# A change to a kernel

A Trainium2 kernel in raw Bass. Each change is traced through the code before it is run; then its result is given, and at the end why.

## The inputs

From the reference program:

~~~python
D_MODEL = 1024
BATCH = 1
SEQ = 256
DEPTH = 2
GRID_W = 64
CTX_LEN = 256
N_MIXERS = 2
N_A_LAYERS = (DEPTH + 1) // 2
N_B_LAYERS = DEPTH // 2
D_FF = 2816
N_MOD = 9
EPS = 1e-6
ROPE_BASE = 10000.0
Q_BLOCK = 128
NEG_INF = -1e30
A_HEADS = 8
A_HEAD_DIM = 64
A_V_DIM = 2 * A_HEAD_DIM
A_QKV_COLS = 3 * A_HEADS * A_V_DIM
A_WIDTH = A_HEADS * A_V_DIM
B_Q_HEADS = 16
B_KV_HEADS = 4
B_HEAD_DIM = 64
B_GROUP = B_Q_HEADS // B_KV_HEADS
B_QKV_COLS = (B_Q_HEADS + 2 * B_KV_HEADS) * B_HEAD_DIM
B_WIDTH = B_Q_HEADS * B_HEAD_DIM
WINDOW = 128
BAND_BLOCK = 128
DEPTH_2 = 1
N_HEADS_DIL = 6
N_HEADS_MOBA = 6
N_HEADS_MEM = 4
N_HEADS_MIX = N_HEADS_DIL + N_HEADS_MOBA + N_HEADS_MEM
HEAD_DIM = D_MODEL // N_HEADS_MIX
W_DIL = N_HEADS_DIL * HEAD_DIM
W_MOBA = N_HEADS_MOBA * HEAD_DIM
W_MEM = N_HEADS_MEM * HEAD_DIM
MIX_WIDTH = W_DIL + W_MOBA + W_MEM
IN_WIDTH = 3 * W_DIL + 3 * W_MOBA + W_MEM
DIL_CONFIGS = ((128, 1), (512, 4), (2048, 16))
MOBA_BLOCK = 256
MOBA_TOPK = 3
def setup_inputs(seed=0):
    out = dict(first_inputs(seed))
    for name, value in second_inputs(seed + 1).items():
        if name != "x":
            out[name + "_2"] = value
    return out
def setup_inputs(seed=0):
    import zlib
    import numpy as np
    out = dict(_drawn_inputs(seed))
    spreads = {}
    factors = {'a_q_gain': 2.822,
     'a_k_gain': 2.705,
     'b_q_gain': 7.103,
     'b_k_gain': 7.031,
     'b_sink': 8.0,
     'qg_dil_2': 5.651,
     'kg_dil_2': 5.344,
     'qg_moba_2': 5.583,
     'kg_moba_2': 5.316,
     'qg_mem_2': 4.609,
     'kg_mem_2': 4.853,
     'g_memtok_2': 3.481,
     'og_dil_2': 15.614,
     'og_moba_2': 15.169,
     'og_mem_2': 20.372,
     'g_ffn_2': 11.875}
    for name, (base, spread) in spreads.items():
        noise = np.random.default_rng([zlib.crc32(name.encode()), seed]).standard_normal(out[name].shape)
        drawn = base * np.exp(spread * noise) if base else spread * noise
        out[name] = jnp.asarray(drawn.astype(out[name].dtype))
    for name, factor in factors.items():
        out[name] = (out[name] * factor).astype(out[name].dtype)
    return out
~~~

## The kernel

This version passes the check below. Parts that the changes do not touch are left out, as marked.

~~~python
from contextlib import ExitStack
import concourse.bass as bass
from concourse import mybir
F32 = mybir.dt.float32
F32R = mybir.dt.float32r
F16 = mybir.dt.float16
U32 = mybir.dt.uint32
ACT = mybir.ActivationFunctionType
ALU = mybir.AluOpType
AX_X = mybir.AxisListType.X
P = 128
D = 1024
KC = D // P
NT = 256
HALVES = 2
FC = 22
WO_T = 3
R = 4
AHEAD = 3
# ... lines 20 to 27 left out
STRIP = 32
# ... lines 29 to 33 left out
BATCH_MAX = 10
SIDE_ADDS = 4 * ADA_TILES
C_AT = 2 * (BATCH_MAX - 1)
# ... lines 37 to 44 left out
EARLY_CHUNKS = ROUTE_CHUNKS + SPREAD_GROUPS
# ... lines 46 to 57 left out
def stream_plan():
    at, first = 0, {}
# ... lines 60 to 65 left out
        first[name] = at
# ... lines 67 to 78 left out
def ring_plan():
    at, first = 0, {}
# ... lines 81 to 86 left out
        first[name] = at
        at += n
    return first, at
RING, N_RING = ring_plan()
# ... lines 91 to 93 left out
def split_at(t):
    return t - max(0, min(t, ADA_TO) - ADA_FROM)
# ... lines 96 to 98 left out
def program(nc, w_stream, x_in, mem_in, small_in, const_in, rope_in, fan_in, mask_in, bias_in, sub_in, gelu_dram, out):
    with ExitStack() as ctx:
        def sb(name, shape, at, dt=F32):
            return nc.alloc_sbuf_tensor_at(name, shape, dt, offset=at)
        def sem(name):
            return ctx.enter_context(nc.semaphore(name))
# ... lines 105 to 107 left out
        w_hi = sb("w_hi", [P, R, D], base + 16 * KB, F32R)
        w_lo = sb("w_lo", [P, R, D], base + 32 * KB, F32R)
        X = sb("X", [P, HALVES, KC, NT], base + 48 * KB)
        H = sb("H", [P, HALVES, 2, KC, NT], base + 64 * KB, F32R)
# ... lines 112 to 115 left out
        act_hi = sb("act_hi", [P, FC, 2 * NT], arena, F32R)
        act_lo = sb("act_lo", [P, FC, 2 * NT], arena + 44 * KB, F32R)
# ... lines 118 to 144 left out
        stage_raw = sb("stage_raw", [P, 2, 512], scratch)
        stage_sq = sb("stage_sq", [P, 2, 512], scratch + 4 * KB)
        stage_rs = sb("stage_rs", [P, 2, 512], scratch + 8 * KB)
        stage_y = sb("stage_y", [P, 2, 512], scratch + 12 * KB)
# ... lines 149 to 186 left out
        bank = [ctx.enter_context(nc.psum_tensor(f"bank{n}", [P, 512], F32)) for n in range(8)]
        in_loaded = sem("in_loaded")
        x_loaded = sem("x_loaded")
        rows_ready = sem("rows_ready")
        turned = sem("turned")
        mod_stored = sem("mod_stored")
        cs_ready = sem("cs_ready")
        mod_ready = sem("mod_ready")
# ... lines 195 to 200 stand in the diff
        sq_ready = sem("sq_ready")
        x_squared = sem("x_squared")
        x_added = sem("x_added")
        x_summed = sem("x_summed")
        sq_used = sem("sq_used")
        x_sq_ready = sem("x_sq_ready")
# ... lines 207 to 223 left out
        silu_done = sem("silu_done")
# ... lines 225 to 244 left out
        def h_ap(kind, c, halves):
            return H[:, :, kind, c, :] if halves == "LC" else H[:, "LC".index(halves), kind, c, :]
# ... lines 247 to 261 left out
        for name, halves, groups, src, (scale, shift), summed in (
                ("pre0", "LC", whole, x_src("LC"), modulated(0, 0, 1), False),
                ("mix_a", "LC", whole, x_src("LC"), modulated(0, 3, 4), True),
                ("post0", "LC", whole, x_src("LC"), modulated(0, 6, 7), True),
                ("pre1", "LC", whole, x_src("LC"), modulated(1, 0, 1), True),
                ("mix_b", "LC", whole, x_src("LC"), modulated(1, 3, 4), True),
# ... lines 268 to 289 left out
        def piece_count(u, m, half=None):
# ... lines 291 to 308 left out
        def next_splits(stage, u, m):
            per = WO_T if stage[:2] == "wo" else 1
# ... lines 311 to 329 left out
        PROJ = {
# ... lines 331 to 371 left out
        STRIPS = {"wi0": bank[4], "pair_a": bank[5], "wi1": bank[4], "wi2": bank[4]}
# ... lines 373 to 385 left out
        def wi_steps(engine, f, step, unrolled=False):
            n, last = hosts(f), FC // 2
# ... lines 388 to 421 left out
        def _(sp):
            for to, src in ((small[:, :], small_in), (consts[:, :, :], const_in)):
                sp.dma_start(to, src).then_inc(in_loaded, 16)
# ... lines 425 to 429 left out
            def load_tile(stage, at, i=0):
# ... lines 431 to 434 left out
                if not isinstance(i, int):
                    if is_ada(t):
                        sp.wait_ge(tile_used, t + 1 - R + R * i)
                    else:
                        sp.wait_ge(lo_ready, split_at(t) + 1 - R + R * i)
                elif t >= R:
                    if is_ada(t - R):
                        sp.wait_ge(tile_used, t + 1 - R)
                    else:
                        sp.wait_ge(lo_ready, split_at(t - R) + 1)
# ... lines 445 to 499 left out
        def _(act):
            chain = [0]
            def link(ins):
                chain[0] += 1
                ins.then_inc(act_chain, 1)
                act.wait_ge(act_chain, chain[0])
            def split(t, i=0, per=0):
                if isinstance(i, int):
                    t, per = t + per * i, 0
# ... lines 509 to 511 left out
                act.wait_ge(raw_loaded[s], 16 * (t // R + 1) + 16 * (per // R) * i)
                if t >= R or per:
                    act.wait_ge(tile_used, t - R + 1 + per * i)
                nc.scalar.activation(w_hi[:, s, :], raw[:, s, :], ACT.Copy).then_inc(hi_ready, 1)
            def batch_out(host):
                if host[:2] == "wi":
                    act.wait_ge(part_summed, groups_before(int(host[2:]) + 1))
                else:
                    act.wait_ge(tile_used, ada_first(HOSTED[host][-1]) + ADA_TILES)
# ... lines 521 to 556 left out
            def norm(name, before={}):
# ... lines 558 to 577 left out
                if n["summed"]:
                    act.wait_ge(x_sums_ready, sums_before(n["update"]) + 1)
# ... lines 580 to 583 left out
                else:
                    at = 0
                    for g, (chunks, size) in enumerate(n["groups"]):
                        for c in chunks:
# ... lines 588 to 590 left out
                            nc.scalar.activation(cols(stage_sq[:, at % 2, :], hv), n["src"](c), ACT.Square,
# ... lines 592 to 604 left out
            def squares(update, m, halves):
                act.wait_ge(x_done, piece_count(update, m, halves[0]))
                if m >= 3:
                    act.wait_ge(acc_ready, acc_count(update, min(m - 2, added_rows(update)[-1])))
                src = X[:, :, m, :] if halves == "LC" else X[:, "LC".index(halves), m, :]
                to = squares_of(m)[:, half_cols(halves)]
                nc.scalar.activation(to.rearrange("p (a n) -> p a n", a=2) if halves == "LC" else to, src, ACT.Square,
                                     scale=D ** -0.5).then_inc(x_sq_ready, 1)
            def rows_out(update, m, tiles):
                halves, n = UPDATES[update]
# ... lines 615 to 617 left out
                squares(update, m, halves if m < KC - n else "L")
            def ffn(f, halves, update):
                w = width(halves)
                t0, t1 = RING[f"wi{f}"], RING[f"wo{f}"]
                if f == 0:
                    act.wait_ge(mem_loaded, 16)
                    ins = nc.scalar.activation(mem_squares[:, :, :], mem[:, :, :], ACT.Square, scale=D ** -0.5)
                    ins.then_inc(mem_sq, 1)
                link(nc.scalar.activation(tiny[:, 8:9], tiny[:, 0:1], ACT.Silu))
                def chunks(i, side, done):
                    for jj in range(2):
                        t = t0 + 2 * jj
# ... lines 630 to 638 stand in the diff
                                             ).then_inc(act_hi_ready, 1)
                    if f == 0 and isinstance(i, int) and i == 0:
                        act.wait_ge(mem_sums, 1)
                        nc.scalar.activation(mem_rs[:, :], bank[6][:, 0:NT], ACT.Sqrt, bias=tiny[:, 0:1]
                                             ).then_inc(mem_root, 1)
                        link(nc.scalar.activation(tiny[:, 8:9], tiny[:, 0:1], ACT.Silu))
                wi_steps(act, f, chunks)
                root_table()
                for m in range(KC):
                    rows_out(update, m, next_splits(f"wo{f}", update, m))
            def project(stage, early=None):
                tiles = PROJ[stage]
                t0 = RING[stage]
# ... lines 652 to 660 left out
                for k, t in enumerate(tiles):
                    w = width(t["halves"])
                    if stage != "qkv_b" or k + AHEAD < len(tiles):
                        split(t0 + k + AHEAD)
                    if early and k == len(tiles) - 1:
                        early(0)
                    act.wait_ge(tile_used, t0 + k + 1)
# ... lines 668 to 673 left out
                    ins = nc.scalar.activation(stage_raw[:, k % 2, 0:w], proj_bank(k)[:, 0:w], ACT.Copy)
# ... lines 675 to 690 left out
            def attend_a():
                def exps(u):
                    p, q = units_a[u]
                    lo, hi = unit_keys("pair_a", q)
# ... lines 695 to 702 left out
                def copies(u):
                    p, q = units_a[u]
                    lo, hi = unit_keys("pair_a", q)
# ... lines 706 to 727 left out
                last = len(units_a)
# ... lines 729 to 750 left out
            def attention(pair):
                plan = PAIRS[pair]
                units, per = plan["units"], plan["per"]
                def exps(u):
                    p, q = units[u]
                    lo, hi = unit_keys(pair, q)
# ... lines 757 to 768 left out
                def copies(u):
                    p, q = units[u]
                    lo, hi = unit_keys(pair, q)
# ... lines 772 to 858 left out
            nc.scalar.activation(H[:, 1, 0, :, :], mem[:, :, :], ACT.Copy).then_inc(mem_split, 1)
# ... lines 860 to 882 left out
            def gelu_out(i, q, first=False, at=0):
                act.wait_ge(tile_used, t0 + at + q + 1 + R * i)
# ... lines 885 to 931 left out
            def hi_of(c, b):
                act.wait_ge(of("peer", "w_ready"), c + 1)
                nc.scalar.activation(pw_hi[:, b, :], pw[:, b, :], ACT.Copy).then_inc(of("peer", "w_hi"), 1)
# ... lines 935 to 938 left out
            def early_v(i, q, last):
                if not (last and q == R - 1):
                    act.wait_ge(tile_used, t1 + q + R * i)
# ... lines 942 to 953 left out
            for b in range(2):
                split(t2 + b + AHEAD)
                act.wait_ge(tile_used, t2 + b + 1)
                gelu_of(EARLY_CHUNKS + b, b)
                hi_of(EARLY_CHUNKS + b, b)
            def two_chunks(i):
                for b in range(2):
# ... lines 961 to 963 left out
                    act.wait_ge(tile_used, t + 1 + 4 * i)
                    gelu_of(c, b)
                    split(t + 1 + AHEAD, i, 4)
                    act.wait_ge(tile_used, t + 2 + 4 * i)
# ... lines 968 to 971 left out
            act.wait_ge(tile_used, N_RING)
# ... lines 973 to 976 left out
        def _(dve):
            chain = [0]
            def link(ins):
                chain[0] += 1
                ins.then_inc(dve_chain, 1)
                dve.wait_ge(dve_chain, chain[0])
            def split(t, i=0, per=0):
                if isinstance(i, int):
                    t, per = t + per * i, 0
# ... lines 986 to 988 left out
                dve.wait_ge(hi_ready, split_at(t) + 1 + per * i)
                nc.vector.tensor_tensor(w_lo[:, s, :], raw[:, s, :], w_hi[:, s, :].bitcast(F32), ALU.subtract
                                        ).then_inc(lo_ready, 1)
            def batch_store(host):
# ... lines 993 to 996 left out
                src = STRIPS[host][:, 0:8 * n].rearrange("p (j n v) -> p n j v", j=4, v=2)
                nc.vector.tensor_tensor(to, src, added[:, :, :, None].to_broadcast([P, n, 4, 2]), ALU.add
                                        ).then_inc(mod_stored, 1)
            def start_store(b):
                dve.wait_ge(turned, b + 1)
                to, added = modulation(0, len(ADA_ORDER))
                src = bank[6 + b][:, 0:16].rearrange("p (j n v) -> p n j v", j=4, v=2)
# ... lines 1004 to 1008 left out
            def norm(name, after={}):
# ... lines 1010 to 1012 left out
                def low(c):
# ... lines 1014 to 1027 left out
                            ins = nc.vector.scalar_tensor_tensor(out=cols(z_buf(c), hv), in0=n["src"](c),
                                                                 scalar=n["scale"](c, 0), in1=cols(rs, hv),
                                                                 op0=ALU.mult, op1=ALU.mult)
                        else:
                            ins = nc.vector.tensor_tensor(cols(z_buf(c), hv), n["src"](c), cols(rs, hv), ALU.mult)
# ... lines 1033 to 1039 left out
            def norm_by_halves(name, split_next, rest_of_update):
# ... lines 1041 to 1049 left out
                def low(step):
# ... lines 1051 to 1053 left out
                    nc.vector.tensor_tensor(H[:, half, 1, c, :], stage_y[:, c % 2, half_cols("LC"[half])],
                                            H[:, half, 0, c, :].bitcast(F32), ALU.subtract).then_inc(hl_ready, 1)
# ... lines 1056 to 1060 left out
                low(0)
                split(split_next[-1])
                z(2)
                low(1)
                rest_of_update()
                z(3)
                low(2)
                z(4)
                low(3)
                z(5)
                low(4)
                turn_rs(1)
                for step in range(6, 2 * KC):
                    z(step)
                    low(step - 1)
                low(2 * KC - 1)
            def update(m, half, src, gate):
                return nc.vector.scalar_tensor_tensor(out=X[:, half, m, :], in0=src, scalar=gate, in1=X[:, half, m, :],
                                                      op0=ALU.mult, op1=ALU.add)
            def add_squares(u, m):
                dve.wait_ge(x_sq_ready, piece_count(u, m))
                w = width(UPDATES[u][0])
                nc.vector.tensor_tensor(stage_sq[:, 0, 0:w], stage_sq[:, 0, 0:w], squares_of(m)[:, 0:w], ALU.add
                                        ).then_inc(acc_ready, 1)
            def late_rows(stage, u, half, gate, per):
                for m in range(KC - late(u), KC):
                    if half == "L":
                        dve.wait_ge(half_done, late_count(u, m))
                    else:
                        dve.wait_ge(tile_used, RING[stage] + per * (m + 1))
                    update(m, "LC".index(half), late_bank(u, m, half)[:, half_cols(half)],
                           gate(m, "LC".index(half))).then_inc(x_done, 1)
            def rows_out(stage, u, gate, per):
                halves, n = UPDATES[u]
                for m in range(KC):
                    for t in next_splits(stage, u, m)[0]:
                        split(t)
                    if m - 1 in added_rows(u):
# ... lines 1099 to 1106 stand in the diff
            def ffn(f, layer, which, halves, up):
                w = width(halves)
                t0, t1 = RING[f"wi{f}"], RING[f"wo{f}"]
                def side_tile(j, n):
                    before = groups_before(f)
                    dve.wait_ge(side_loaded[n % 2], 16 * (2 * before + n // 2 + 1) + 32 * j)
                    for k in range(2):
                        for v in range(2):
                            add = 4 * n + 2 * k + v
                            src, scale = ada_side[:, n % 2, k * 512:(k + 1) * 512], cs[:, 2 * n + k, C_AT + v:C_AT + v + 1]
                            if add >= 2:
                                dve.wait_ge(side_added, SIDE_ADDS * before + add - 1 + SIDE_ADDS * j)
                                ins = nc.vector.scalar_tensor_tensor(out=part[:, v, :], in0=src, scalar=scale,
                                                                     in1=part[:, v, :], op0=ALU.mult, op1=ALU.add)
                            else:
                                if not (isinstance(j, int) and before + j == 0):
                                    dve.wait_ge(part_summed, before + j)
                                ins = nc.vector.tensor_scalar(part[:, v, :], src, scale, None, ALU.mult)
                            ins.then_inc(side_added, 1)
                def chunks(i, side, done):
                    for jj in range(2):
# ... lines 1128 to 1144 stand in the diff
                            side_tile(side, 2 * jj + 1)
                    if f == 0 and isinstance(i, int) and i == 0:
                        dve.wait_ge(mem_root, 1)
                        link(nc.vector.reciprocal(mem_rs[:, :], mem_rs[:, :]))
                        for c in range(KC):
                            ins = nc.vector.scalar_tensor_tensor(out=mem[:, c, :], in0=mem[:, c, :],
                                                                 scalar=sm("g_mem", c), in1=mem_rs[:, :],
# ... lines 1152 to 1169 left out
            def project(stage, early=None):
                tiles = PROJ[stage]
                t0 = RING[stage]
# ... lines 1173 to 1178 left out
                def scaled(k):
# ... lines 1180 to 1185 left out
                    to = stage_y[:, y % 2, 0:w] if t["rope"] else dest(t)
                    nc.vector.scalar_tensor_tensor(out=to, in0=stage_raw[:, k % 2, 0:w], scalar=sm(t["gain"]), in1=rs,
                                                   op0=ALU.mult, op1=ALU.mult).then_inc(of(stage, "y_ready"), 1)
                def second(k):
# ... lines 1190 to 1196 left out
                    src = bank[4 + z % 2][:, 0:w]
# ... lines 1198 to 1259 left out
            def attend_a():
                def maxima(u):
                    p, q = units_a[u]
                    lo, hi = unit_keys("pair_a", q)
# ... lines 1264 to 1271 left out
                def weigh(u):
                    p, q = units_a[u]
                    lo, hi = unit_keys("pair_a", q)
# ... lines 1275 to 1283 left out
                def o_squares(p):
                    dve.wait_ge(of("pair_a", "o_sq"), p + 1)
                    nc.vector.tensor_reduce(o_sums[:, p, :], stage_sq[:, p % 2, :].rearrange("p (q e) -> p q e", q=4),
                                            AX_X, ALU.add).then_inc(of("pair_a", "o_summed"), 1)
# ... lines 1288 to 1301 left out
                def low(c):
# ... lines 1303 to 1309 left out
                last = len(units_a)
# ... lines 1311 to 1342 left out
            def attention(pair):
                plan = PAIRS[pair]
                units, per = plan["units"], plan["per"]
                def maxima(u):
                    p, q = units[u]
                    lo, hi = unit_keys(pair, q)
# ... lines 1349 to 1356 left out
                    for c in range(2):
                        src = bank[2 * b + c][:, 0:n]
                        head = 2 * p + c
                        if pair == "pair_b":
                            add, least = mask[:, q, :], sm("sink", head)
                        else:
                            add = bias[:, head, q, :] if head < 12 else zeros[:, 0:NT]
# ... lines 1364 to 1371 left out
                def weigh(u):
                    p, q = units[u]
                    lo, hi = unit_keys(pair, q)
# ... lines 1375 to 1385 left out
                def low(p):
# ... lines 1387 to 1417 left out
            nc.vector.tensor_reduce(strip_sum[:, :], ident.rearrange("p (n w) -> p w n", w=STRIP)[:, 0:C_AT + 2, :], AX_X,
                                    ALU.add).then_inc(cs_ready, 1)
# ... lines 1420 to 1427 left out
            def first_norm():
# ... lines 1429 to 1440 left out
                def low(c):
# ... lines 1442 to 1526 left out
            def route_low(n):
                t = RING["peer"] + AHEAD + n
                if n == 0 or n - 1 not in own_lows:
                    dve.wait_ge(lo_ready, split_at(t))
# ... lines 1531 to 1595 left out
            dve.wait_ge(lo_ready, split_at(RING["peer"] + ROUTE_CHUNKS + AHEAD))
            def onehots(i, q, first):
# ... lines 1598 to 1601 left out
                for n in range(TOKENS_PER_GROUP):
                    nc.vector.tensor_scalar(spread2[:, q % 2, n, :], iota16[:, :], idx_T[:, 1, bass.ds(tok + n, 1)], None,
                                            ALU.is_equal)
                    for part in range(2):
                        gate = idx_T[:, 2, bass.ds(tok + n, 1)] if part == 0 else gate_lo[:, bass.ds(tok + n, 1)]
# ... lines 1607 to 1617 left out
            def weight(c, b, src):
                nc.vector.tensor_tensor(pw[:, b, :], src, G[:, c, :], ALU.mult).then_inc(of("peer", "w_ready"), 1)
            def weight_low(c, b):
                dve.wait_ge(of("peer", "w_hi"), c + 1)
                nc.vector.tensor_tensor(pw_lo[:, b, :], pw[:, b, :], pw_hi[:, b, :].bitcast(F32), ALU.subtract
                                        ).then_inc(of("peer", "w_lo"), 1)
# ... lines 1624 to 1656 left out
            dve.wait_ge(tile_used, N_RING)
# ... lines 1658 to 1660 left out
            for c in range(KC):
                dve.wait_ge(of("peer", "out_turned"), c - c % 2 + 2)
                nc.vector.tensor_tensor(X[:, 0, c, :], X[:, 0, c, :],
                                        bank[4 + c // 2][:, (c % 2) * NT:(c % 2 + 1) * NT], ALU.add).then_inc(of("peer", "out_ready"), 1)
        @block.gpsimd
        def _(pool):
            def norm_by_halves(name):
                n = NORMS[name]
                for step in range(2 * KC):
                    half, c = step // KC, step % KC
                    cut = half_cols("LC"[half])
# ... lines 1672 to 1674 left out
                    nc.gpsimd.tensor_scalar(stage_y[:, c % 2, cut], z_buf(c)[:, cut], n["scale"](c, half),
                                            n["shift"](c, half), ALU.mult, ALU.add).then_inc(y_ready, 1)
            def norm(name):
                n = NORMS[name]
                for c in range(KC):
# ... lines 1680 to 1682 left out
                    for b in range(len(n["halves"])):
                        half = "LC".index(n["halves"][b])
                        cut = slice(b * NT, (b + 1) * NT)
                        ins = nc.gpsimd.tensor_scalar(stage_y[:, c % 2, cut], z_buf(c)[:, cut], n["scale"](c, half),
                                                      n["shift"](c, half), ALU.mult, ALU.add)
                    ins.then_inc(y_ready, 1)
            def project(stage):
                for t in PROJ[stage]:
# ... lines 1691 to 1696 left out
                    nc.gpsimd.tensor_tensor(stage_z[:, 1, 0:w], stage_y[:, y % 2, 0:w], rope[:, 0, 0:w], ALU.mult
                                            ).then_inc(of(stage, "cos_ready"), 1)
            def low_parts(steps):
                for n in steps:
                    t = RING["peer"] + AHEAD + n
                    if n == steps[0]:
                        pool.wait_ge(lo_ready, split_at(t))
                    pool.wait_ge(hi_ready, split_at(t) + 1)
                    nc.gpsimd.tensor_tensor(w_lo[:, t % R, :], raw[:, t % R, :], w_hi[:, t % R, :].bitcast(F32),
                                            ALU.subtract).then_inc(lo_ready, 1)
            for name in ("mix_a", "qkv_a", "post0", "pre1", "mix_b", "qkv_b", "post1"):
# ... lines 1708 to 1719 left out
                           ).then_inc(of("peer", "iota_ready"), 1)
            for steps in POOL_LOWS:
                low_parts(steps)
        @block.tensor
        def _(pe):
            def passes(to, s, block_at, hi, lo, first, last):
                cut = slice(block_at * P, (block_at + 1) * P)
# ... lines 1727 to 1732 stand in the diff
                    ins = passes(to[:, 0:width(halves)], t % R, k, h_ap(0, k, halves), h_ap(1, k, halves),
                                 k == 0, k == KC - 1)
                ins.then_inc(tile_used, 1)
            def strips(to, n, tile, row, first):
                for k in range(2):
                    at = STRIP * ((2 * n + k) % 4)
                    ins = nc.tensor.matmul(to[at:at + STRIP, :], cs[:, 2 * n + k, C_AT - 2 * row:C_AT - 2 * row + STRIP],
                                           tile[:, k * 512:(k + 1) * 512], start=first and n < 2, stop=n >= 2, skip_group_check=True)
# ... lines 1741 to 1756 left out
            def side_sum(f, j):
                to, first = STRIPS[f"wi{f}"], 2 * BATCH_MAX - 1
                pe.wait_ge(side_added, SIDE_ADDS * (groups_before(f) + j + 1))
                for v in range(2):
                    for half in range(2):
                        at, cut = STRIP * (2 * v + half), slice(half * NT, (half + 1) * NT)
                        ins = nc.tensor.matmul(to[at:at + STRIP, cut], row_pick[:, first - 2 * j - v:first - 2 * j - v + STRIP],
                                               part[:, v, cut], start=j == 0, stop=j == hosts(f) - 1, skip_group_check=True)
# ... lines 1765 to 1768 left out
            def ada_product(pair, g, tiles):
# ... lines 1770 to 1773 left out
                for n in tiles:
                    strips(STRIPS[pair], n, raw[:, (ada_first(g) + n) % R, :], row, row == 0).then_inc(tile_used, 1)
# ... lines 1776 to 1786 left out
            def x_sums(update, half):
                direct = range(KC - max(1, late(update)), KC)
                cut = half_cols(half)
                pe.wait_ge(acc_ready, acc_count(update, added_rows(update)[-1]))
                nc.tensor.matmul(sums_bank(half)[:, cut], ones, stage_sq[:, 0, cut], start=True, stop=False,
                                 skip_group_check=True)
                for m in direct:
                    pe.wait_ge(x_sq_ready, piece_count(update, m, half[0]))
                    ins = nc.tensor.matmul(sums_bank(half)[:, cut], ones, squares_of(m)[:, cut], start=False,
                                           stop=m == KC - 1, skip_group_check=True)
                ins.then_inc(x_sums_ready, 1)
            def first_by_halves(name, targets, t0):
                n = NORMS[name]
                for step in range(2 * KC):
                    half, k = step // KC, step % KC
                    pe.wait_ge(hl_ready, n["chunk_at"] + step + 1)
                    for at, to in enumerate(targets):
                        if step == 0:
                            pe.wait_ge(lo_ready, split_at(t0 + at) + 1)
                        ins = passes(to[:, half_cols("LC"[half])], (t0 + at) % R, k, h_ap(0, k, "LC"[half]),
                                     h_ap(1, k, "LC"[half]), k == 0, k == KC - 1)
                        if step == 2 * KC - 1:
                            ins.then_inc(tile_used, 1)
                    if step == 1:
                        x_sums(n["update"], "C")
            def first_products(name, targets, t0, halves):
                if NORMS[name]["by_halves"]:
                    first_by_halves(name, targets, t0)
                    return
                pe.wait_ge(lo_ready, split_at(t0) + len(targets))
                if name in ("post1", "ffn_c"):
                    keep_warm(bank[3], 3)
                w = width(halves)
# ... lines 1820 to 1827 stand in the diff
                t0 = RING["wi0"]
                for k in chunks:
                    pe.wait_ge(hl_ready, k + 1)
                    for n in range(AHEAD):
                        if k == 0:
                            pe.wait_ge(lo_ready, split_at(t0 + n) + 1)
                        ins = passes(bank[n][:, :], (t0 + n) % R, k, h_ap(0, k, "LC"), h_ap(1, k, "LC"), k == 0, k == KC - 1)
                        if k == KC - 1:
                            ins.then_inc(tile_used, 1)
            def ffn(f, name, halves, update):
                w = width(halves)
                t0, t1 = RING[f"wi{f}"], RING[f"wo{f}"]
                def steps(i, side, done):
                    if isinstance(i, int) and i == 0:
                        if f:
                            first_products(name, bank[0:AHEAD], t0, halves)
                        else:
                            first_chunks(range(2, KC))
                        if f == 0:
                            pe.wait_ge(mem_sq, 1)
                            for c in range(KC):
# ... lines 1849 to 1858 stand in the diff
                            batch_turn(f"wi{f}")
                wi_steps(pe, f, steps, True)
                if f == 0:
                    pe.wait_ge(mem_root, 1)
                if hosts(f):
                    pe.wait_ge(mod_stored, BATCH[f"wi{f}"] + 1)
                def row(m, half, sums_at=None):
                    cut = half_cols(half)
                    whole_row = m < KC - late(update)
                    to = bank[4 + m % 4] if whole_row else late_bank(update, m, half)
                    for kk in range(WO_T):
                        t = t1 + WO_T * m + kk
                        pe.wait_ge(lo_ready, split_at(t) + 1)
# ... lines 1872 to 1878 stand in the diff
                            ins.then_inc(tile_used, 1)
                    if not whole_row and half == "L":
                        ins.then_inc(half_done, 1)
                rows(update, row)
            def rows(update, row):
                halves, n = UPDATES[update]
                for m in range(KC - n):
                    if m >= 4:
                        pe.wait_ge(x_done, piece_count(update, m - 4))
                    row(m, halves)
                for half in "LC" if n else ():
                    for m in range(KC - n, KC):
                        pe.wait_ge(x_done, piece_count(update, m - 4 if half == "L" else 4 + m - (KC - n)))
                        row(m, half, 3 if half == "C" and m == KC - n else None)
                if not n:
                    x_sums(update, halves)
            def project(stage, name=None, early=None):
                tiles = PROJ[stage]
                t0 = RING[stage]
                if name:
                    first_products(name, [proj_bank(k) for k in range(AHEAD)], t0, tiles[0]["halves"])
                def tile_product(k):
# ... lines 1901 to 1906 left out
                    product(proj_bank(k), t0 + k, tiles[k]["halves"])
# ... lines 1908 to 1968 left out
            def attend_a():
                last = PROJ["qkv_a"][-1]
                pe.wait_ge(of("qkv_a", "y_ready"), last["y"])
                pe.wait_ge(of("qkv_a", "z_ready"), last["z"])
                def scores(u):
                    p, q = units_a[u]
                    lo, hi = unit_keys("pair_a", q)
# ... lines 1976 to 1982 left out
                def transposes(u):
                    p, q = units_a[u]
                    lo, hi = unit_keys("pair_a", q)
# ... lines 1986 to 1992 left out
                def values(p):
# ... lines 1994 to 1997 left out
                    for q in range(4):
                        cut = slice(q * P, (q + 1) * P)
                        first = unit_keys("pair_a", q)[0] // P
# ... lines 2001 to 2004 left out
                last = len(units_a)
# ... lines 2006 to 2020 left out
            def turn_heads(heads):
                for c in heads:
# ... lines 2023 to 2025 left out
                    for q in range(4):
                        cut = slice(q * P, (q + 1) * P)
                        ins = nc.tensor.transpose(head_bank(c)[:, cut], Q[:, c, cut], ident)
                    ins.then_inc(of("pair_a", "o_turned"), 1)
            def first_heads(targets, t0):
                turn_heads(range(4))
                for k in range(KC):
                    pe.wait_ge(of("pair_a", "ol_ready"), k + 1)
                    for n, to in enumerate(targets):
                        if k == 0:
                            pe.wait_ge(lo_ready, split_at(t0 + n) + 1)
                        ins = passes(to[:, :], (t0 + n) % R, k, h_ap(0, k, "LC"), h_ap(1, k, "LC"), k == 0, k == KC - 1)
                        if k == KC - 1:
                            ins.then_inc(tile_used, 1)
                    if k + 4 < KC:
                        turn_heads(range(k + 4, k + 5))
            def attention(pair):
                plan = PAIRS[pair]
                units, per, stage = plan["units"], plan["per"], plan["proj"]
                tiles = PROJ[stage]
                q_of = Qc if pair == "pair_c" else Q
                def scores(u):
                    p, q = units[u]
                    lo, hi = unit_keys(pair, q)
# ... lines 2050 to 2067 left out
                def transposes(u):
                    p, q = units[u]
                    lo, hi = unit_keys(pair, q)
# ... lines 2071 to 2080 left out
                def values(u):
# ... lines 2082 to 2088 left out
                    cut = slice(q * P, (q + 1) * P)
# ... lines 2090 to 2099 left out
                def first(u):
# ... lines 2101 to 2116 left out
            def project_out(stage, halves, update, name=None):
# ... lines 2118 to 2122 left out
                def row(m, half, sums_at=None):
# ... lines 2124 to 2129 left out
                    pe.wait_ge(lo_ready, split_at(t0 + m) + 1)
# ... lines 2131 to 2135 left out
                    ins.then_inc(half_done if half == "L" else tile_used, 1)
# ... lines 2137 to 2155 left out
            first, steps = attention("pair_b")
# ... lines 2157 to 2162 left out
            first, steps = attention("pair_c")
# ... lines 2164 to 2182 left out
            for n in range(3):
                for t in range(2):
                    src = sel[:, n, t, :] if n < 2 else gate_tok[:, t, :]
# ... lines 2186 to 2215 left out
            def down(t, c, b, i=0, per=0, first=False):
                pe.wait_ge(lo_ready, split_at(t) + 1 + per * i)
                pe.wait_ge(of("peer", "w_lo"), c + 1)
# ... lines 2219 to 2225 left out
                ins.then_inc(tile_used, 1)
# ... lines 2227 to 2241 left out
            for c in range(KC):
                dh, cut = c // 4, slice(c * P, (c + 1) * P)
# ... lines 2244 to 2248 left out
def kernel(**inputs):
# ... lines 2250 to 2268 left out
    first = EARLY_CHUNKS
# ... lines 2270 to 2343 left out
~~~

## The check

Each version is built for the chip and then run in the instruction-level simulator with its race detector on. The run must end, and the outputs must be finite and agree with the reference within bounds. A version can fail by a data race, a semaphore race, a deadlock, NaN or inf, wrong values, a read of memory that it has not written, or a refusal by the build. The simulator fills memory that was never written with NaN and refuses most reads of bytes that still belong to an earlier tile.

## Change 1, to the kernel above

~~~diff
--- before.py
+++ after.py
@@ -195,6 +195,7 @@
         mem_split = sem("mem_split")
         raw_loaded = [sem(f"raw_loaded{s}") for s in range(R)]
         hi_ready = sem("hi_ready")
+        gate_added = sem("gate_added")
         lo_ready = sem("lo_ready")
         tile_used = sem("tile_used")
         x_done = sem("x_done")
@@ -630,9 +631,13 @@
                         if done and jj == 1:
                             batch_out(f"wi{f}")
                         split(t + AHEAD, i, 4)
-                        act.wait_ge(tile_used, t + 1 + 4 * i)
-                        nc.scalar.activation(stage_raw[:, jj, 0:w], bank[2 * jj][:, 0:w], ACT.Silu
-                                             ).then_inc(silu_done, 1)
+                        if f == 3:
+                            act.wait_ge(gate_added, 2 * i + jj + 1)
+                            src = stage_y[:, jj, NT:2 * NT]
+                        else:
+                            act.wait_ge(tile_used, t + 1 + 4 * i)
+                            src = bank[2 * jj][:, 0:w]
+                        nc.scalar.activation(stage_raw[:, jj, 0:w], src, ACT.Silu).then_inc(silu_done, 1)
                         split(t + 1 + AHEAD, i, 4)
                         act.wait_ge(a_ready, FC * f + 2 * i + jj + 1)
                         nc.scalar.activation(act_hi[:, 2 * i + jj, 0:w], stage_y[:, jj, 0:w], ACT.Copy
@@ -1099,8 +1104,12 @@
                         add_squares(u, m - 1)
                     if m < KC - n:
                         dve.wait_ge(tile_used, RING[stage] + per * (m + 1))
-                        for half in range(len(halves)):
-                            ins = update(m, half, bank[4 + m % 4][:, half * NT:(half + 1) * NT], gate(m, half))
+                        if stage == "wo3":
+                            link(update(m, 0, bank[4 + m % 4][:, 0:NT], gate(m, 0)))
+                            ins = update(m, 0, bank[4 + m % 4][:, NT:2 * NT], gate(m, 0))
+                        else:
+                            for half in range(len(halves)):
+                                ins = update(m, half, bank[4 + m % 4][:, half * NT:(half + 1) * NT], gate(m, half))
                         ins.then_inc(x_done, 1)
                 if n:
                     late_rows(stage, u, "L", gate, per)
@@ -1128,17 +1137,32 @@
                         t = t0 + 2 * jj
                         j = FC * f + 2 * i + jj
                         split(t + AHEAD, i, 4)
+                        if f == 3:
+                            dve.wait_ge(tile_used, t + 1 + 4 * i)
+                            nc.vector.tensor_reduce(stage_y[:, jj, NT:2 * NT],
+                                                    bank[2 * jj][:, :].rearrange("p (a n) -> p n a", a=2), AX_X, ALU.add
+                                                    ).then_inc(gate_added, 1)
                         split(t + 1 + AHEAD, i, 4)
                         if done and jj == 1:
                             batch_store(f"wi{f}")
-                        dve.wait_ge(silu_done, j + 1)
-                        dve.wait_ge(tile_used, t + 2 + 4 * i)
-                        nc.vector.tensor_tensor(stage_y[:, jj, 0:w], stage_raw[:, jj, 0:w], bank[2 * jj + 1][:, 0:w],
+                        if f == 3:
+                            dve.wait_ge(tile_used, t + 2 + 4 * i)
+                            link(nc.vector.tensor_reduce(stage_raw[:, jj, NT:2 * NT],
+                                                         bank[2 * jj + 1][:, :].rearrange("p (a n) -> p n a", a=2), AX_X,
+                                                         ALU.add))
+                            dve.wait_ge(silu_done, j + 1)
+                            linear = stage_raw[:, jj, NT:2 * NT]
+                        else:
+                            dve.wait_ge(silu_done, j + 1)
+                            dve.wait_ge(tile_used, t + 2 + 4 * i)
+                            linear = bank[2 * jj + 1][:, 0:w]
+                        nc.vector.tensor_tensor(stage_y[:, jj, 0:w], stage_raw[:, jj, 0:w], linear,
                                                 ALU.mult).then_inc(a_ready, 1)
                         if side is not None:
                             side_tile(side, 2 * jj)
                         dve.wait_ge(act_hi_ready, j + 1)
-                        nc.vector.tensor_tensor(act_lo[:, 2 * i + jj, 0:w], stage_y[:, jj, 0:w],
+                        low = act_hi[:, 2 * i + jj, NT:2 * NT] if f == 3 else act_lo[:, 2 * i + jj, 0:w]
+                        nc.vector.tensor_tensor(low, stage_y[:, jj, 0:w],
                                                 act_hi[:, 2 * i + jj, 0:w].bitcast(F32), ALU.subtract
                                                 ).then_inc(act_lo_ready, 1)
                         if side is not None:
@@ -1727,6 +1751,16 @@
                 nc.tensor.matmul(to, w_hi[:, s, cut], hi, start=first, stop=False, skip_group_check=True)
                 nc.tensor.matmul(to, w_hi[:, s, cut], lo, start=False, stop=False, skip_group_check=True)
                 return nc.tensor.matmul(to, w_lo[:, s, cut], hi, start=False, stop=last, skip_group_check=True)
+            print("RING",RING)
+            def wide_passes(to, s, block_at, both, hi, first, last):
+                cut = slice(block_at * P, (block_at + 1) * P)
+                nc.tensor.matmul(to[:, :], w_hi[:, s, cut], both, start=first, stop=False, skip_group_check=True)
+                return nc.tensor.matmul(to[:, 0:NT], w_lo[:, s, cut], hi, start=False, stop=last, skip_group_check=True)
+            def wide_product(to, t, i=0, per=0):
+                pe.wait_ge(lo_ready, t + 1 + per * i)
+                for k in range(KC):
+                    ins = wide_passes(to, t % R, k, H[:, 0, :, k, :], h_ap(0, k, "L"), k == 0, k == KC - 1)
+                ins.then_inc(tile_used, 1)
             def product(to, t, halves, i=0, per=0):
                 pe.wait_ge(lo_ready, split_at(t) + 1 + per * i)
                 for k in range(KC):
@@ -1820,8 +1854,11 @@
                 for k in range(KC):
                     pe.wait_ge(hl_ready, NORMS[name]["chunk_at"] + k + 1)
                     for n, to in enumerate(targets):
-                        ins = passes(to[:, 0:w], (t0 + n) % R, k, h_ap(0, k, halves), h_ap(1, k, halves), k == 0,
-                                     k == KC - 1)
+                        if name == "post1":
+                            ins = wide_passes(to, (t0 + n) % R, k, H[:, 0, :, k, :], h_ap(0, k, "L"), k == 0, k == KC - 1)
+                        else:
+                            ins = passes(to[:, 0:w], (t0 + n) % R, k, h_ap(0, k, halves), h_ap(1, k, halves), k == 0,
+                                         k == KC - 1)
                         if k == KC - 1:
                             ins.then_inc(tile_used, 1)
             def first_chunks(chunks):
@@ -1849,10 +1886,16 @@
                                 ins = nc.tensor.matmul(bank[6][:, 0:NT], ones, mem_squares[:, c, :], start=c == 0,
                                                        stop=c == KC - 1)
                             ins.then_inc(mem_sums, 1)
-                        product(bank[AHEAD], t0 + AHEAD, halves)
+                        if f == 3:
+                            wide_product(bank[AHEAD], t0 + AHEAD)
+                        else:
+                            product(bank[AHEAD], t0 + AHEAD, halves)
                         return
                     for q in range(4):
-                        product(bank[q], t0 + q, halves, i, 4)
+                        if f == 3:
+                            wide_product(bank[q], t0 + q, i, 4)
+                        else:
+                            product(bank[q], t0 + q, halves, i, 4)
                         if q == 1 and hosts(f) and isinstance(i, int) and i <= hosts(f):
                             side_sum(f, i - 1)
                         if q == 2 and done:
@@ -1872,7 +1915,10 @@
                         pe.wait_ge(act_lo_ready, FC * f + min(FC, KC * (kk + 1)))
                         for k in range(min(KC, FC - KC * kk)):
                             j = KC * kk + k
-                            ins = passes(to[:, cut], t % R, k, act_hi[:, j, cut], act_lo[:, j, cut], j == 0, j == FC - 1)
+                            if f == 3:
+                                ins = wide_passes(to, t % R, k, act_hi[:, j, :], act_hi[:, j, 0:NT], j == 0, j == FC - 1)
+                            else:
+                                ins = passes(to[:, cut], t % R, k, act_hi[:, j, cut], act_lo[:, j, cut], j == 0, j == FC - 1)
                             if j == sums_at:
                                 x_sums(update, "L")
                         if whole_row or half == "C":
~~~

### Trace

1. The diff, hunk by hunk.
 - Semaphores: adds `gate_added`.
 - ACT `ffn.chunks`: for f == 3 SiLU reads `stage_y[:, jj, NT:2 * NT]` after `gate_added`, not `bank[2 * jj]` after `tile_used`.
 - DVE `rows_out`: for `wo3`, two linked `update` calls add both 256-column halves of `bank[4 + m % 4]` into X half 0.
 - DVE `ffn.chunks`: for f == 3, `tensor_reduce` folds the halves of `bank[2 * jj]` into `stage_y` and of `bank[2 * jj + 1]` into `stage_raw`; the low part goes to `act_hi[..., NT:2 * NT]`.
 - PE: adds a build-time `print`, `wide_passes` and `wide_product`; the latter waits on `lo_ready`.
 - PE `first_products`: `post1` uses `wide_passes` on banks 0 to 2.
 - PE `ffn.steps`: f == 3 uses `wide_product` on banks 0 to 3.
 - PE `row`: f == 3 uses `wide_passes` over `act_hi`.

2. `gate_added`. DVE increments it once per (i, jj); ACT waits `2 * i + jj + 1`. First trip: 1, 2. Trip 5: 11, 12. Last trip i = 10: 21, 22. Only f == 3 uses it, so it starts at 0 there. Can the next reduce overwrite `stage_y[:, jj, NT:]` while SiLU still reads it? Before trip i + 1, DVE has passed `dve.wait_ge(silu_done, j + 1)` for the same jj, and that counts the completed SiLU. It closes.

3. The operands of the reduces. `bank[2 * jj][:, :].rearrange("p (a n) -> p n a", a=2)` is [128, 256, 2], reduced over X to [128, 256]: one PSUM input on VectorE, fp32, SBUF output. That is legal; the Trainium skill allows VectorE one PSUM tensor input. The second reduce is inside `link`, so DVE waits for its completion before the multiply reads `stage_raw[:, jj, NT:2 * NT]`. ACT writes only `stage_raw[:, jj, 0:w]`; with w = 256 (halves "L" for this FFN, as `h_ap(0, k, "L")` in the added code implies) the two are disjoint.

4. `wide_passes`. `H[:, 0, :, k, :]` is [128, 2, 256], high and low parts of half L, into a 512-column bank: one matmul forms w_hi·hi in columns 0:256 and w_hi·lo in 256:512. The second adds w_lo·hi to columns 0:256. The starting matmul covers the whole bank, so by the PSUM rules its `first_mm` opens the accumulation for both halves. The fold afterwards gives the three-term sum of `passes`. The arithmetic is right.

5. Bank reuse. Could PE write bank 0 for trip i + 1 before DVE folded it? Tile t0 + 4 needs its low part from `split(t + 1 + AHEAD, i, 4)` at jj = 0, which DVE issues after the reduce of bank 0. ACT makes the high part only after `gate_added`, which is that reduce's completion, and DVE's split waits on `hi_ready`. So bank 0 is free. Bank 1's reduce is linked before the jj = 1 split of t0 + 5. It closes if the `lo_ready` threshold is the right one, which needs its own step.

6. The `lo_ready` threshold. `product` waits `pe.wait_ge(lo_ready, split_at(t) + 1 + per * i)`. `wide_product` waits `pe.wait_ge(lo_ready, t + 1 + per * i)`. These differ by `max(0, min(t, ADA_TO) - ADA_FROM)`. Is that zero at wi3?
 - The ring carries ADA tiles that are never split: `ada_product` multiplies `raw[:, (ada_first(g) + n) % R, :]` directly, and `load_tile` waits `tile_used` rather than `lo_ready` behind them. Only `split` and `low_parts` increment `lo_ready`.
 - These tiles go to `STRIPS[pair]`, whose non-wi key is `pair_a`, the first layer's attention. That is ahead of wi3, which follows `post1` of the second layer.
 - Tiles per ADA group: `strips` uses `cs[:, 2 * n + k]` with `start=first and n < 2, stop=n >= 2`, and `side_tile` runs n = 0 to 3, so `ADA_TILES` is 4.
 The exact `ADA_FROM` and `ADA_TO` are left out, but with one group the gap D is 4, and it is larger with more. D is not zero at wi3.

7. Does a threshold too high by D only delay PE, or can it never be met? Let t0 = `RING["wi3"]`. `first_products` waits `split_at(t0) + 3`, correctly, then uses tiles t0 to t0 + 2 and raises `tile_used` to t0 + 3. Next comes `wide_product(bank[AHEAD], t0 + AHEAD)`, waiting for `lo_ready >= t0 + 4`.
 - The right value would be t0 + 4 − D, the count once tile t0 + 3 is split.
 - How far can splitting go while t0 + 3 is unused? ACT at jj = 0 splits t0 + 3, passes `gate_added` 1 (bank 0 is ready), and splits t0 + 4. DVE splits t0 + 3, folds bank 0, splits t0 + 4, folds bank 1 (`tile_used` t0 + 2), multiplies and writes the low part.
 - At jj = 1 ACT splits t0 + 5; DVE folds bank 2 on `tile_used` t0 + 3 and both split t0 + 6.
 - Then DVE stops at `dve.wait_ge(tile_used, t + 2 + 4 * i)` = t0 + 4, the product PE has not begun. ACT stops at `a_ready`, which needs that DVE multiply.
 - Independently, tile t0 + 7 shares slot (t0 + 3) % 4, and ACT's split of it waits `tile_used` t0 + 4.
 So `lo_ready` tops out at t0 + 7 − D. With D = 4 that is t0 + 3, below t0 + 4; a larger D is further short.

8. Could another engine raise `lo_ready`? Pool's `low_parts` handles tiles from `RING["peer"] + AHEAD`, after wi3, and waits `lo_ready` itself. No other printed increment exists. PE waits for `lo_ready`, DVE waits for `tile_used` from PE, ACT waits for DVE: a closed cycle.

9. Remaining places. `rows_out` for `wo3` links the first update before the second reads the same X row, as the skill's warning about same-engine read-after-write demands. In `row`, `act_lo_ready` orders the low part in `act_hi[..., NT:]` before PE reads it. The `print` emits no instruction. None of these is reached before the cycle in step 7, and nothing earlier in the kernel is altered.

10. Weighing. The arithmetic, folds and new semaphore hold up. The wait in `wide_product` omits `split_at`, so at the fourth tile of wi3 it asks for a count that cannot arrive while that tile is unused. This holds on every schedule, given at least four unsplit ADA tiles before wi3. The forecast is a run that hangs with PE on `lo_ready`, DVE on `tile_used` and ACT on `a_ready`.

Verdict before the run: it deadlocks (chance of passing: 4 in 100).

### Result

The version deadlocked.

~~~text
DeadlockException: Deadlock detected!
simulate(): machine quiescent with 40 timeline(s) still parked — deadlock:
  core 0 I-17160: parked on SemWait { wait: SyncWait { sync_type: semaphore, id: 114, ant_name: Some("lo_ready"), wait_mode: sem_ge_imm, wait_value: Some(268), wait_reg: None }, receive_overhead_ns: 29 }
  core 0 I-204
~~~

## Trying a fix

Steps 6 and 7 found it: wait value 268 on `lo_ready` is likely PE's t0 + 4, without `split_at`; the cut message names no engine. Separately, `link` in `ffn.chunks` freezes its count if wi3 trips are rolled, so that wait needs an i-dependent count too.

~~~diff
--- before.py
+++ after.py
@@ -197,4 +197,5 @@
         hi_ready = sem("hi_ready")
         gate_added = sem("gate_added")
+        linear_added = sem("linear_added")
         lo_ready = sem("lo_ready")
         tile_used = sem("tile_used")
@@ -1148,7 +1149,8 @@
                         if f == 3:
                             dve.wait_ge(tile_used, t + 2 + 4 * i)
-                            link(nc.vector.tensor_reduce(stage_raw[:, jj, NT:2 * NT],
-                                                         bank[2 * jj + 1][:, :].rearrange("p (a n) -> p n a", a=2), AX_X,
-                                                         ALU.add))
+                            nc.vector.tensor_reduce(stage_raw[:, jj, NT:2 * NT],
+                                                    bank[2 * jj + 1][:, :].rearrange("p (a n) -> p n a", a=2), AX_X,
+                                                    ALU.add).then_inc(linear_added, 1)
+                            dve.wait_ge(linear_added, 2 * i + jj + 1)
                             dve.wait_ge(silu_done, j + 1)
                             linear = stage_raw[:, jj, NT:2 * NT]
@@ -1758,5 +1760,5 @@
                 return nc.tensor.matmul(to[:, 0:NT], w_lo[:, s, cut], hi, start=False, stop=last, skip_group_check=True)
             def wide_product(to, t, i=0, per=0):
-                pe.wait_ge(lo_ready, t + 1 + per * i)
+                pe.wait_ge(lo_ready, split_at(t) + 1 + per * i)
                 for k in range(KC):
                     ins = wide_passes(to, t % R, k, H[:, 0, :, k, :], h_ap(0, k, "L"), k == 0, k == KC - 1)
~~~

With `split_at`, PE asks for t0 + 4 − D, which the splits of tile t0 + 3 reach, so the cycle opens. `linear_added` rises once per (i, jj), so its wait holds whether trips are rolled or unrolled, and `dve_chain` stays in step with `chain`. It costs one more semaphore. What remains is a fault hidden behind the hang, in left-out lines such as `late_bank` or the wi3 loop; that seems less likely than a pass. Chance of passing: 80 in 100.

The patched version passed the check.

The patched version passed the simulator check; it was not run on a chip. This confirms that the hang is gone, with no other fault hidden behind it that the check finds. The patch cures the fault and keeps the wide passes, at the price of one more semaphore. The `linear_added` hunk rests on the left-out `wi_steps`, as the try's "if" admits; no run tested it alone, so its need is not proven. Only the `split_at` hunk changes a wait on `lo_ready`, the semaphore that the message names.

## Why change 1 failed

A wait must ask for a count that its increments can reach. The rule comes from the code: ADA tiles take places in the ring but are never split, so a ring index has to go through `split_at` before it is compared with `lo_ready`. Before the change, `product` held that mapping, and the wi3 tiles after the first three went through it. By the code, a chip would hang too.

The trace in hindsight. The forecast was right. Steps 6 to 8 decided it; the bound t0 + 7 − D recounts correctly. Step 3 is false for a rolled body: "so DVE waits for its completion". `link` fixes its wait at build time from `chain[0]`, while `i` may be a runtime value (`isinstance(i, int)` guards, `4 * i` waits). In a rolled body the fixed count is already met on later trips, so no wait there holds the multiply until the fold has completed; how `wi_steps` rolls f == 3 is left out. Step 9's `wo3` link leans on the same claim. Step 6 rested on the left-out `ADA_FROM` and `ADA_TO`; the result supports D of at least 4. Its "Only `split` and `low_parts` increment `lo_ready`" goes beyond the printed lines: the last line of `route_low`, which handles `peer` tiles after wi3, is left out.

To carry over. When a new helper copies a wait on a shared count, check that it keeps the mapping from index to count, such as `split_at`, wherever some indices never increment the semaphore.
